# A change to a kernel

A Trainium2 kernel in raw Bass. Each change is traced through the code before it is run; then its result is given, and at the end why.

## The inputs

From the reference program:

~~~python
D_MODEL = 1024
BATCH = 1
SEQ = 2048
DEPTH = 1
DEC_BATCH = 8
DEC_SEQ = 1
PAST_LEN = 2048
PAGE_SIZE = 128
HEAD_DIM = 64
N_HEADS = 8
D_ATT = N_HEADS * HEAD_DIM
D_CONV = D_MODEL - D_ATT
D_MIX = D_ATT + D_CONV
DILATED_CFGS = ((128, 1), (512, 4), (2048, 16))
WIN_MAX = max(w for w, _ in DILATED_CFGS)
ATT_BLK = 128
CONV_W = 31
NUM_BUCKETS = 32
MAX_DISTANCE = WIN_MAX
N_GROUPS = 4
EXPERTS_PER_GROUP = 8
N_EXPERTS = N_GROUPS * EXPERTS_PER_GROUP
TOP_K = 2
D_EXPERT = 512
EXPERT_BLK = 128
EPS = 1e-6
NEG_INF = -1e30
D_IN = 3 * D_ATT + 2 * D_CONV
kernel_name = 'hybrid_dilated_attn_conformer_conv_hmoe_step'
_drawn_inputs = setup_inputs
def setup_inputs(seed: int = 0) -> dict:
    key = jax.random.key(seed)
    ks = jax.random.split(key, 26)
    nrm = lambda k, s, sc: jax.random.normal(k, s, jnp.float32) * sc
    D = D_MODEL
    return {
        'x_prompt': nrm(ks[0], (BATCH, SEQ, D), 1.0),
        'x_sample': nrm(ks[1], (DEC_BATCH, DEC_SEQ, D), 1.0),
        'cache_k': nrm(ks[2], (DEPTH, DEC_BATCH, WIN_MAX, N_HEADS, HEAD_DIM), 1.0),
        'cache_v': nrm(ks[3], (DEPTH, DEC_BATCH, WIN_MAX, N_HEADS, HEAD_DIM), 1.0),
        'state_conv': nrm(ks[4], (DEPTH, DEC_BATCH, CONV_W - 1, D_CONV), 0.5),
        'c_prompt': nrm(ks[5], (BATCH, D), 1.0),
        'c_sample': nrm(ks[6], (DEC_BATCH, D), 1.0),
        'rel_bias': nrm(ks[7], (NUM_BUCKETS, N_HEADS), 0.1),
        'w_ada': nrm(ks[8], (DEPTH, D, 6 * D), 0.5 * D ** -0.5),
        'b_ada': nrm(ks[9], (DEPTH, 6 * D), 0.01),
        'g_norm1': 1.0 + nrm(ks[10], (DEPTH, D), 0.01),
        'w_in': nrm(ks[11], (DEPTH, D, D_IN), D ** -0.5),
        'conv_w': nrm(ks[12], (DEPTH, CONV_W, D_CONV), CONV_W ** -0.5),
        'conv_b': nrm(ks[13], (DEPTH, D_CONV), 0.01),
        'ln_g': 1.0 + nrm(ks[14], (DEPTH, D_CONV), 0.01),
        'ln_b': nrm(ks[15], (DEPTH, D_CONV), 0.01),
        'w_out': nrm(ks[16], (DEPTH, D_MIX, D), D_MIX ** -0.5),
        'g_norm2': 1.0 + nrm(ks[17], (DEPTH, D), 0.01),
        'w_router_group': nrm(ks[18], (DEPTH, D, N_GROUPS), D ** -0.5),
        'b_router_group': nrm(ks[19], (DEPTH, N_GROUPS), 0.01),
        'w_router_expert': nrm(ks[20], (DEPTH, D, N_EXPERTS), D ** -0.5),
        'b_router_expert': nrm(ks[21], (DEPTH, N_EXPERTS), 0.01),
        'w_expert_gate': nrm(ks[22], (DEPTH, N_EXPERTS, D, D_EXPERT), D ** -0.5),
        'w_expert_up': nrm(ks[23], (DEPTH, N_EXPERTS, D, D_EXPERT), D ** -0.5),
        'w_expert_down': nrm(ks[24], (DEPTH, N_EXPERTS, D_EXPERT, D), D_EXPERT ** -0.5),
        'g_final': 1.0 + nrm(ks[25], (D,), 0.01),
    }
def setup_inputs(seed=0):
    import zlib
    import numpy as np
    out = dict(_drawn_inputs(seed))
    spreads = {}
    factors = {'rel_bias': 8.0,
     'b_ada': 3.798,
     'g_norm1': 5.799,
     'conv_b': 8.0,
     'ln_g': 8.0,
     'ln_b': 8.0,
     'g_norm2': 7.69,
     'b_router_group': 8.0,
     'b_router_expert': 15.304,
     'g_final': 32.063}
    for name, (base, spread) in spreads.items():
        noise = np.random.default_rng([zlib.crc32(name.encode()), seed]).standard_normal(out[name].shape)
        drawn = base * np.exp(spread * noise) if base else spread * noise
        out[name] = jnp.asarray(drawn.astype(out[name].dtype))
    for name, factor in factors.items():
        out[name] = (out[name] * factor).astype(out[name].dtype)
    return out
~~~

## The kernel

This version passes the check below. Parts that the changes do not touch are left out, as marked.

~~~python
from contextlib import ExitStack
import math
import numpy as np
import concourse.bass as bass
import concourse.mybir as mybir
from concourse.alu_op_type import AluOpType as ALU
F32 = mybir.dt.float32
F32R = mybir.dt.float32r
I32 = mybir.dt.int32
U32 = mybir.dt.uint32
ACT = mybir.ActivationFunctionType
AX = mybir.AxisListType
ds = bass.ds
P = 128
SEQ = 2048
DEC = 8
D = 1024
KD = D // P
HEADS = 8
DH = 64
DATT = HEADS * DH
DCONV = D - DATT
KC = DCONV // P
DIN = 3 * DATT + 2 * DCONV
TAPS = 31
# ... lines 26 to 28 left out
BUCKETS = 32
GROUPS = 4
PER = 8
NEXP = GROUPS * PER
DEXP = 512
KF = DEXP // P
# ... lines 35 to 38 left out
ROWS = SEQ + DEC
CAP = (ROWS + P - 1) // P * P
MAXBLK = NEXP + (2 * ROWS) // P + 1
VEC = 384
NUMW = DATT + 2 * HEADS
def t5_bucket(dist):
    n = np.maximum(np.asarray(dist), 0)
    half = BUCKETS // 2
# ... lines 47 to 49 left out
def constant_columns():
# ... lines 51 to 73 left out
    parts["lower"] = np.tile((np.arange(NEXP)[None, :] < np.arange(NEXP)[:, None]).reshape(1, -1), (P, 1))
# ... lines 75 to 86 left out
    at, cols = {}, []
    n = 0
    for name, a in parts.items():
        at[name] = (n, a.shape[1])
        cols.append(np.asarray(a, np.float32))
        n += a.shape[1]
    return at, np.ascontiguousarray(np.concatenate(cols, axis=1))
def decoder_step(nc, t, const_at, stop_after=99):
    with ExitStack() as whole:
        def persistent(name, shape, dt=F32):
            return whole.enter_context(nc.sbuf_tensor(name, shape, dt))
        K = persistent("K", [P, t["constants"].shape[1]])
        def const(name, rows=P):
            n, w = const_at[name]
            return K[0:rows, n:n + w]
# ... lines 102 to 143 left out
    def sem(name):
        mine.append(nc.alloc_semaphore(name))
        return mine[-1]
# ... lines 147 to 151 left out
def setup_and_modulation(nc, t, dr, const, K, state, WIN_SB):
    NCH = 6 * D // 512
    with ExitStack() as ctx:
        def sb(name, shape, dt=F32):
            return ctx.enter_context(nc.sbuf_tensor(name, shape, dt))
        def ps(name, shape):
            return ctx.enter_context(nc.psum_tensor(name, shape, F32))
        sem = stage_semaphores(nc, ctx)
        CN = sb("CN", [P, D])
# ... lines 161 to 167 left out
        VE = sb("VE", [HEADS, 3 * VEC])
        Z = sb("Z", [P, NEXP * CAP // P], I32)
        TP = ps("TP0", [P, KD, P])
        MP = ps("MP0", [P, 2, 512])
        BP = ps("BP0", [P, 4, 512])
# ... lines 173 to 181 left out
        with nc.Block() as block:
# ... lines 183 to 228 left out
            def _(dve):
# ... lines 230 to 234 left out
                for b in range(3):
                    last = nc.vector.tensor_copy(VE[:, b * VEC:(b + 1) * VEC], BP[0:HEADS, b, 0:VEC])
# ... lines 237 to 244 left out
            def _(pe):
                pe.wait_ge(consts_in, 16)
                pe.wait_ge(silu_ready, 1)
                for k in range(KD):
                    last = nc.tensor.transpose(TP[:, k], CN[:, k * P:(k + 1) * P], const("ident"))
# ... lines 250 to 265 left out
def input_projection(nc, t, dr, const, WIN_SB):
    with ExitStack() as ctx:
        def sb(name, shape, dt=F32):
            return ctx.enter_context(nc.sbuf_tensor(name, shape, dt))
        def ps(name, shape):
            return ctx.enter_context(nc.psum_tensor(name, shape, F32))
        sem = stage_semaphores(nc, ctx)
# ... lines 273 to 277 left out
        CW, TAPW = sb("CW", [TAPS + 1, DCONV]), sb("TAPW", [P, KC, TAPS + 1])
        GEXT = sb("GEXT", [P, KC, TAPS - 1 + P])
        CONV = sb("CONV", [P, KC, P])
        TP = ps("TP1", [P, KD, P])
        PJ = ps("PJ", [P, 5, 512])
        GT = ps("GT", [P, KC, P])
        mods_in, gain_ready, taps_in = sem("mods_in"), sem("gain_ready"), sem("taps_in")
        taps_psum, taps_ready, ext_zero = sem("taps_psum"), sem("taps_ready"), sem("ext_zero")
        x_in, ssq_ready, ms_ready, rstd_ready = sem("x_in"), sem("ssq_ready"), sem("ms_ready"), sem("rstd_ready")
# ... lines 287 to 297 left out
        with nc.Block() as block:
            @block.sync
            def _(sp):
                for n, which in enumerate((1, 0)):
                    dst = (GAIN, SHIFT)[n]
# ... lines 303 to 436 left out
            def _(pe):
                pe.wait_ge(taps_in, 32)
                for c in range(KC):
                    last = nc.tensor.transpose(GT[:, c, 0:TAPS + 1], CW[:, c * P:(c + 1) * P], const("ident")[0:TAPS + 1, 0:TAPS + 1])
# ... lines 441 to 446 left out
                        mm = nc.tensor.transpose(TP[:, k], H[:, k * P:(k + 1) * P], const("ident"))
# ... lines 448 to 458 left out
                        mm = nc.tensor.transpose(GT[:, c], GLU[:, c * P:(c + 1) * P], const("ident"))
# ... lines 460 to 474 left out
def prompt_attention(nc, t, dr, const):
# ... lines 476 to 486 left out
    HH = HEADS // 2
    branch = [s[1] for s in segments for _ in range(s[2])]
    width = [s[0] for s in segments for _ in range(s[2])]
    shape = [(branch[g], width[g - 1] if g else 0, width[g], width[g + 1] if g + 1 < BLOCKS else 0) for g in range(BLOCKS)]
# ... lines 491 to 505 left out
    with ExitStack() as ctx:
        def sb(name, shape, dt=F32):
            return ctx.enter_context(nc.sbuf_tensor(name, shape, dt))
        def ps(name, shape):
            return ctx.enter_context(nc.psum_tensor(name, shape, F32))
        sem = stage_semaphores(nc, ctx)
# ... lines 512 to 532 left out
        with nc.Block() as block:
            @block.sync
            def _(sp):
# ... lines 536 to 539 left out
                def load(g, seg, j):
                    nk, b, _, r, n = seg
                    n1 = n(j)
                    own, first = (n1 * P, (n1 - nk + 1) * P) if isinstance(n1, int) else (sp.snap(n1 * P), sp.snap((n1 - nk + 1) * P))
# ... lines 544 to 563 left out
            def _(pool):
# ... lines 565 to 575 left out
                def store(g, seg, j):
                    nk, b, _, r, n = seg
                    n1 = n(j)
                    first = pool.snap(n1 * P) if not isinstance(n1, int) else n1 * P
# ... lines 580 to 587 left out
                for n, seg in enumerate(segments):
                    last = seg[2] - 1 if n == len(segments) - 1 else seg[2]
# ... lines 590 to 635 left out
            def _(act):
                def take_probs(g, nk):
                    for u in range(2):
                        act.wait_ge(p_turned, g * 4 + (u + 1) * 2 // nk)
                        nc.scalar.copy(PTS[:, u], TB[u][:]).then_inc(first_pt, 1)
# ... lines 641 to 653 left out
                def take_rows(g):
                    act.wait_ge(pv_done, g + 1)
                    wait(act, o_out, g * 16)
                    nc.scalar.copy(O[:], OP[:]).then_inc(o_taken, 1)
# ... lines 658 to 667 left out
            def _(pe):
# ... lines 669 to 671 left out
                        mm = nc.tensor.transpose(TQ[:, h], QN[:, h * P:(h + 1) * P], const("ident"))
                    mm.then_inc(q_turned, 1)
                def turn_k(g, nk, u):
                    if u == 0:
                        pe.wait_ge(k_in, g * 16 + 16)
                    for n in range(4):
                        pair, k = u * HH // nk + n // nk, n % nk
                        mm = nc.tensor.transpose(TB[u][:, n], KN[:, k, pair * P:(pair + 1) * P], const("ident"))
# ... lines 680 to 693 left out
                        mm = nc.tensor.transpose(TB[u % 2][:, n], PR[head // HH][:, head % HH, k * P:(k + 1) * P], const("ident"))
                    mm.then_inc(p_turned, 2 // nk)
                def values(g, nk, u):
# ... lines 697 to 700 left out
                    for n in range(4):
                        head, k = u * 4 // nk + n // nk, n % nk
                        cols = slice(head // 2 * P, head // 2 * P + P)
# ... lines 704 to 706 left out
                def round_(g, b, before, nk, behind):
# ... lines 708 to 716 left out
                    for n, u in enumerate(range(max(units - 2, 0), units)):
# ... lines 718 to 731 left out
def decode_mixers(nc, t, dr, const, state):
# ... lines 733 to 735 left out
    with ExitStack() as ctx:
        def sb(name, shape, dt=F32):
            return ctx.enter_context(nc.sbuf_tensor(name, shape, dt))
        def ps(name, shape):
            return ctx.enter_context(nc.psum_tensor(name, shape, F32))
        sem = stage_semaphores(nc, ctx)
        R = sb("DROWS", [DEC, 4, DATT])
# ... lines 743 to 746 left out
        P0, P8 = sb("P0", [BH, 1]), sb("P8", [DEC, HEADS])
        PTD, PB, OM = sb("PTD", [P, 3, BH]), sb("PB", [P, 3, HEADS]), sb("OM", [HEADS, DATT])
        ROW, ATT, A0 = sb("ROW", [1, DATT]), sb("ATT", [DEC, DATT]), sb("A0", [DEC, DATT])
        ST, CWR = sb("ST", [4 * TS, 2, DCONV]), sb("CWR", [4 * TS, DCONV])
        WL, CB, LG, LB = sb("WL", [DEC, DCONV]), sb("CB", [DEC, DCONV]), sb("LGD", [DEC, DCONV]), sb("LBD", [DEC, DCONV])
        CVN, BS, MV, VE, RS, TH = sb("CVN", [DEC, DCONV]), sb("BSD", [DEC, 6]), sb("MVD", [DEC, 2]), sb("VED", [DEC, 1]), sb("RSD", [DEC, 1]), sb("THD", [DEC, DCONV])
        MIX = sb("MIXD", [DEC, D])
        STP, PTP, OD, OR, CP = ps("STP", [BH, 3, P]), ps("PTP", [P, 3, BH]), ps("OD", [HEADS, DATT]), ps("OR", [P, DATT]), ps("CP", [DEC, DCONV])
        rows_in, conv_in, k_in, v_in = sem("rows_in"), sem("conv_in"), sem("dk_in"), sem("dv_in")
        mul_done, red_done, s_turned, s0_done, n0_out, n0_in = sem("mul_done"), sem("red_done"), sem("s_turned"), sem("s0_done"), sem("n0_out"), sem("n0_in")
        step, exp_ready, p0_ready, p0_out, p8_in = sem("softmax_step"), sem("dexp_ready"), sem("p0_ready"), sem("p0_out"), sem("p8_in")
        p_turned, ptd_ready, pb_ready, od_done, om_ready, or_done, row_ready, row_out, att_in = (sem("p_turned"), sem("ptd_ready"), sem("pb_ready"), sem("od_done"),
                                                                                               sem("om_ready"), sem("or_done"), sem("row_ready"), sem("row_out"), sem("att_in"))
        row_free = sem("row_free")
        cstep, conv_sum, var_ready, rs_ready, th_ready, mix_ready, mix_out, state_out = (sem("cstep"), sem("conv_sum"), sem("var_ready"), sem("rs_ready"), sem("th_ready"),
                                                                                        sem("mix_ready"), sem("mix_out"), sem("state_out"))
        with nc.Block() as block:
            @block.sync
            def _(sp):
                sp.dma_start(R[:], dr["dec"].rearrange("n b c -> b n c")).then_inc(rows_in, 16)
                with sp.Fori(0, DEC) as b:
                    sp.wait_ge(red_done, b + 1)
                    sp.dma_start(QB[:], dr["dec"][0, ds(b, 1), :].to_broadcast([P, DATT])).then_inc(k_in, 16)
                    for n, dil in enumerate(DILATIONS):
                        keys = t["cache_k"][ds(b, 1), (WIN - P * dil) * DATT:].rearrange("a (p x) -> (a p) x", p=P)[:, 0:DATT]
                        sp.dma_start(CK[:, n], keys).then_inc(k_in, 16)
                with sp.Fori(0, DEC) as b:
                    sp.wait_ge(od_done, b + 1)
                    for n, dil in enumerate(DILATIONS):
                        vals = t["cache_v"][ds(b, 1), (WIN - P * dil) * DATT:].rearrange("a (p x) -> (a p) x", p=P)[:, 0:DATT]
                        sp.dma_start(CV[:, n], vals).then_inc(v_in, 16)
            @block.gpsimd
            def _(pool):
                pool.dma_start(t["new_conv_sample"][:, 0:(TS - 1) * DCONV], t["state_conv"][:, DCONV:]).then_inc(state_out, 16)
                pool.dma_start(t["new_conv_sample"][:, (TS - 1) * DCONV:], dr["dec"][3]).then_inc(state_out, 16)
                for b in range(4):
                    pool.dma_start(CWR[b * TS:(b + 1) * TS, :], t["conv_w"][0, 0:TS, :]).then_inc(conv_in, 16)
                pool.dma_start(ST[:], t["state_conv"].rearrange("b (w c) -> (b w) c", w=TS).rearrange("(n r) c -> r n c", n=2)).then_inc(conv_in, 16)
                for dst, src in ((WL, t["conv_w"][0, TS:TAPS, :]), (CB, t["conv_b"]), (LG, t["ln_g"]), (LB, t["ln_b"])):
                    pool.dma_start(dst[:], src.to_broadcast([DEC, DCONV])).then_inc(conv_in, 16)
# ... lines 787 to 798 left out
                with pool.Fori(0, DEC) as b:
                    pool.wait_ge(row_ready, b + 1)
                    pool.dma_start(dr["mix"][ds(b, 1), 0:DATT], ROW[:]).then_inc(row_out, 16)
                    pool.wait_ge(row_out, b * 16 + 16)
                    pool.sem_inc(row_free, 1)
                pool.wait_ge(row_out, 16 * DEC)
                pool.dma_start(ATT[:], dr["mix"][:, 0:DATT]).then_inc(att_in, 16)
                pool.wait_ge(mix_ready, 2)
                pool.dma_start(dr["mix"], MIX[:]).then_inc(mix_out, 16)
                pool.wait_ge(mix_out, 16)
                pool.wait_ge(state_out, 32)
            @block.scalar
            def _(act):
                act.wait_ge(cstep, 8)
                nc.scalar.activation(TH[:], CVN[:], ACT.Tanh, scale=0.5).then_inc(th_ready, 1)
                act.wait_ge(step, 4)
                nc.scalar.activation(PE_[:], SS[:], ACT.Exp, bias=NMD[:], scale=1.0, accum_out=LD[:]).then_inc(exp_ready, 1)
            @block.vector
            def _(dve):
                dve.sem_inc(red_done, 1)
                dve.wait_ge(rows_in, 16)
                nc.vector.tensor_tensor(QK0[:], R[:, 0], R[:, 1], ALU.mult).then_inc(mul_done, 1)
                dve.wait_ge(mul_done, 1)
                nc.vector.tensor_reduce(S0[:], QK0[:].rearrange("b (h e) -> b h e", e=DH), AX.X, ALU.add).then_inc(s0_done, 1)
                dve.wait_ge(conv_in, 16 * 9)
                nc.vector.tensor_tensor(ST[:], ST[:], CWR[:, None, :].to_broadcast([4 * TS, 2, DCONV]), ALU.mult).then_inc(cstep, 1)
# ... lines 825 to 835 left out
                nc.vector.tensor_scalar(CVN[:], CVN[:], MV[:, 0:1], RS[:], ALU.subtract, ALU.mult).then_inc(cstep, 1)
# ... lines 837 to 842 left out
                with dve.Fori(0, DEC) as b:
                    dve.wait_ge(k_in, b * 64 + 64)
                    nc.vector.tensor_tensor(TMP[:], CK[:], QB[:, None, :].to_broadcast([P, 3, DATT]), ALU.mult).then_inc(mul_done, 1)
                    dve.wait_ge(mul_done, b + 2)
                    nc.vector.tensor_reduce(SC[:, :, ds(b * HEADS, HEADS)], TMP[:].rearrange("p n (h e) -> p n h e", e=DH), AX.X, ALU.add).then_inc(red_done, 1)
# ... lines 848 to 864 left out
                with dve.Fori(0, DEC) as b:
                    dve.wait_ge(od_done, b + 1)
                    nc.vector.tensor_copy(PB[:], PTD[:, :, ds(b * HEADS, HEADS)]).then_inc(pb_ready, 1)
# ... lines 868 to 874 left out
                nc.vector.tensor_tensor(A0[:].rearrange("b (h e) -> b h e", e=DH), R[:, 2].rearrange("b (h e) -> b h e", e=DH),
                                        P8[:, :, None].to_broadcast([DEC, HEADS, DH]), ALU.mult).then_inc(step, 1)
# ... lines 877 to 879 left out
            def _(pe):
                pe.sem_inc(od_done, 1)
                pe.sem_inc(row_free, 1)
# ... lines 883 to 888 left out
                    mm = nc.tensor.transpose(STP[:, n], SC[:, n], const("ident"))
# ... lines 890 to 892 left out
                    mm = nc.tensor.transpose(PTP[:, n], SS[:, n * P:(n + 1) * P], const("ident")[0:BH, 0:BH])
# ... lines 894 to 902 left out
def output_projection_and_routing(nc, t, dr, const, state):
# ... lines 904 to 910 left out
    def there(tile, last=TILES):
# ... lines 912 to 919 left out
    with ExitStack() as ctx:
        def sb(name, shape, dt=F32):
            return ctx.enter_context(nc.sbuf_tensor(name, shape, dt))
        def ps(name, shape):
            return ctx.enter_context(nc.psum_tensor(name, shape, F32))
        sem = stage_semaphores(nc, ctx)
# ... lines 926 to 931 left out
        BS, MV, VE, RS, Y, TH = sb("BS3", [P, 6]), sb("MV3", [P, 2]), sb("VE3", [P, 1]), sb("RS3", [P, 1]), sb("Y3", [P, DCONV]), sb("TH3", [P, DCONV])
# ... lines 933 to 944 left out
        weights_in, mods_in, gain_ready, preset = sem("w3_in"), sem("mods3_in"), sem("gain3_ready"), sem("preset")
        br_in, cc_in, x_in = sem("br_in"), sem("cc_in"), sem("x3_in")
# ... lines 947 to 957 left out
        with nc.Block() as block:
            @block.sync
            def _(sp):
                for n, (dst, part) in enumerate(((GATE, 2), (GAIN, 4), (SHIFT, 3))):
                    sp.dma_start(dst[:, 0], dr["mod"][DEC:DEC + 1, part * D:(part + 1) * D].to_broadcast([P, D])).then_inc(mods_in, 16)
                    sp.dma_start(dst[0:DEC, 1], dr["mod"][0:DEC, part * D:(part + 1) * D]).then_inc(mods_in, 16)
                sp.dma_start(G2[:], t["g_norm2"].to_broadcast([P, D])).then_inc(mods_in, 16)
                sp.dma_start(LNG[:], t["ln_g"].to_broadcast([P, DCONV])).then_inc(mods_in, 16)
                sp.dma_start(LNB[:], t["ln_b"].to_broadcast([P, DCONV])).then_inc(mods_in, 16)
                sp.dma_start(BR[:, 0:GROUPS], t["b_router_group"].to_broadcast([P, GROUPS])).then_inc(mods_in, 16)
                sp.dma_start(BR[:, GROUPS:], t["b_router_expert"].to_broadcast([P, NEXP])).then_inc(mods_in, 16)
                def load(i, row):
                    if not isinstance(i, int):
                        sp.sem_inc(loading, 1)
                    sp.dma_start(NB[:], dr["num"].rearrange("b s c -> s b c")[ds(row, P)]).then_inc(br_in, 16)
                    sp.dma_start(ST[:], dr["stat"].rearrange("b s c -> s b c")[ds(row, P)]).then_inc(br_in, 16)
                    sp.dma_start(CC[:], dr["conv"].rearrange("(c p) s -> p c s", p=P)[:, :, ds(row, P)]).then_inc(cc_in, 16)
                def round_(i):
# ... lines 976 to 985 left out
                    if there(i):
                        n = rows_of(i)
                        src = t["x_sample"][:, 0] if n == DEC else t["x_prompt"][0, ds(row, P)]
# ... lines 989 to 1091 left out
            def _(dve):
# ... lines 1093 to 1138 left out
                def route(i):
                    at = [0]
                    def step(ins):
                        at[0] += 1
                        ins.then_inc(rstep, 1)
                        dve.wait_ge(rstep, i * RST + at[0])
# ... lines 1145 to 1156 left out
                    nc.vector.tensor_tensor(DV[:], V8[:, 1:2], V8[:, 0:1], ALU.subtract).then_inc(gap_ready, 1)
                    step(nc.vector.max_index(I8[:], V8[:], L8[:]))
                    assert at[0] == RST
                def choose(i):
                    nc.vector.tensor_copy(I2[:], I8[:, 0:2]).then_inc(cstep, 1)
                    dve.wait_ge(cstep, i * 5 + 1)
                    stt(EID[:], GF[:].to_broadcast([P, 2]), float(PER), I2[:], ALU.mult, ALU.add).then_inc(cstep, 1)
                    dve.wait_ge(cstep, i * 5 + 2)
                    nc.vector.tensor_tensor(OH[:], const("iota")[:, None, :].to_broadcast([P, 2, NEXP]), EID[:, :, None].to_broadcast([P, 2, NEXP]), ALU.is_equal).then_inc(cstep, 1)
# ... lines 1166 to 1174 left out
                    nc.vector.tensor_copy(state["weight"][:, ds(i, 1)] if not isinstance(i, int) else state["weight"][:, i:i + 1], W1[:, None, :]).then_inc(w_done, 1)
                    nc.vector.tensor_copy(state["expert"][:, ds(i, 1)] if not isinstance(i, int) else state["expert"][:, i:i + 1], EID[:, None, :]).then_inc(w_done, 1)
                def rank(i, rows):
                    dve.wait_ge(rank_done, i + 1)
                    nc.vector.tensor_tensor(CNT[0:rows], CNT[0:rows], A[0:rows], ALU.add).then_inc(counted, 1)
                    nc.vector.tensor_tensor(RSEL[:], OH[:], RP[:, None, :].to_broadcast([P, 2, NEXP]), ALU.mult).then_inc(kstep, 1)
# ... lines 1181 to 1183 left out
                    nc.vector.tensor_copy(state["rank"][:, ds(i, 1)] if not isinstance(i, int) else state["rank"][:, i:i + 1], R2[:, None, :]).then_inc(kstep, 1)
# ... lines 1185 to 1211 left out
            def _(pe):
# ... lines 1213 to 1217 left out
                        mm = nc.tensor.transpose(CP[:, c], CC[:, c], const("ident"))
# ... lines 1219 to 1226 left out
                        mm = nc.tensor.transpose(TPS[:, k], MIX[:, k * P:(k + 1) * P], const("ident"))
                    mm.then_inc(mix_turned, 1)
                def project(i):
# ... lines 1230 to 1232 left out
                    for n in range(D // 512):
                        for k in range(KD):
                            mm = nc.tensor.matmul(OP[:, n * 512:(n + 1) * 512], MT[:, k], WO[:, k, n * 512:(n + 1) * 512], start=k == 0, stop=k == KD - 1)
                    mm.then_inc(proj_done, 1)
                def logits(i):
                    pe.wait_ge(h2_ready, i + 1)
                    for k in range(KD):
                        mm = nc.tensor.transpose(HPS[:, k], H2[:, k * P:(k + 1) * P], const("ident"))
# ... lines 1241 to 1244 left out
                    for k in range(KD):
                        mm = nc.tensor.matmul(LP[:], H2T[:, k], WR[:, k], start=k == 0, stop=k == KD - 1)
# ... lines 1247 to 1252 left out
                    nc.tensor.matmul(RP[:], const("before", rows), A[0:rows], start=True, stop=False)
# ... lines 1254 to 1271 left out
def experts(nc, t, dr, const, state):
    with ExitStack() as ctx:
        def sb(name, shape, dt=F32):
            return ctx.enter_context(nc.sbuf_tensor(name, shape, dt))
        def ps(name, shape):
            return ctx.enter_context(nc.psum_tensor(name, shape, F32))
# ... lines 1278 to 1285 stand in the diff
        LO = [sb(f"LO{n}", [P, KD * DEXP], F32R) for n in range(3)]
        HALF = KD * DEXP // 2
# ... lines 1288 to 1297 stand in the diff
        step, table_ready = sem("table_step"), sem("table_ready")
        def tables(dve):
            at = [0]
            def then(ins):
                at[0] += 1
                ins.then_inc(step, 1)
                dve.wait_ge(step, at[0])
            then(nc.vector.tensor_tensor(CMP[:], state["count"][:, :, None].to_broadcast([P, NEXP, 16]),
                                         const("thresholds")[:, None, :].to_broadcast([P, NEXP, 16]), ALU.is_gt))
            then(nc.vector.tensor_reduce(NBLK[:], CMP[:], AX.X, ALU.add))
            then(nc.vector.tensor_scalar(NBLK[:], NBLK[:], 1.0, None, ALU.add))
            then(nc.vector.tensor_tensor(LOW[:], const("lower").rearrange("p (a b) -> p a b", b=NEXP), NBLK[:, None, :].to_broadcast([P, NEXP, NEXP]), ALU.mult))
            then(nc.vector.tensor_reduce(START[:], LOW[:], AX.X, ALU.add))
            then(nc.vector.tensor_tensor(END[:], START[:], NBLK[:], ALU.add))
            then(nc.vector.tensor_copy(table[:, 0:NEXP], START[:]))
            nc.vector.tensor_copy(table[:, NEXP:], END[:]).then_inc(table_ready, 1)
            dve.wait_ge(table_ready, 1)
        def destinations(dve):
            at = [7]
            def then(ins):
                at[0] += 1
                ins.then_inc(step, 1)
                dve.wait_ge(step, at[0])
            expert = state["expert"][:].rearrange("p t n -> p (t n)")
            then(nc.vector.tensor_tensor(SEL[:], const("iota")[:, None, :].to_broadcast([P, ALLT * 2, NEXP]),
                                         expert[:, :, None].to_broadcast([P, ALLT * 2, NEXP]), ALU.is_equal))
            then(nc.vector.tensor_tensor(SEL[:], SEL[:], START[:, None, :].to_broadcast([P, ALLT * 2, NEXP]), ALU.mult))
            then(nc.vector.tensor_reduce(BASE[:], SEL[:], AX.X, ALU.add))
            then(nc.vector.scalar_tensor_tensor(out=state["dest"][:].rearrange("p t n -> p (t n)"), in0=BASE[:], scalar=float(P),
                                                in1=state["rank"][:].rearrange("p t n -> p (t n)"), op0=ALU.mult, op1=ALU.add))
        def bounds(engine, e):
            first = engine.value_load(table[0:1, ds(e, 1)], min_val=0, max_val=MAXBLK)
            end = engine.value_load(table[0:1, ds(e + NEXP, 1)], min_val=1, max_val=MAXBLK)
            return first, end
        def first_and_last(engine, e):
            first, end = bounds(engine, e)
            return first, engine.snap(end - 1)
        raw = [w[:].rearrange("p k n -> p (k n)") for w in (W1, W3, W2)]
        come = (w1_in, w3_in, w2_in)
        with nc.Block() as block:
            @block.sync
            def _(sp):
# ... lines 1340 to 1352 stand in the diff
                    pool.wait_ge(x_turned, b + 1)
                    pool.sem_inc(fetching, 1)
                    pool.indirect_dma_start(XG[:], None, dr["h2"], bass.IndirectOffsetOnAxis(ap=IDX[:].bitcast(U32), axis=0)).then_inc(x_in, 16)
                pool.wait_ge(table_ready, 1)
                with pool.Fori(0, NEXP) as e:
                    first, end = bounds(pool, e)
                    with pool.Fori(first, end) as b:
                        slot = nc.s_assert_within(pool.snap(e * CAP + (b - first) * P), 0, NEXP * CAP - P,
                                                  skip_runtime_bounds_check_because="an expert's blocks stay inside its CAP slots")
                        pool.dma_start(IDX[:], dr["slot"][ds(slot, P), :]).then_inc(idx_in, 16)
                        pool.wait_ge(idx_in, b * 16 + 16)
                        gather(b)
                        pool.wait_ge(x_in, b * 16 + 16)
                blocks = pool.value_load(table[0:1, 2 * NEXP - 1:2 * NEXP], min_val=1, max_val=MAXBLK)
                gather(blocks)
# ... lines 1368 to 1406 stand in the diff
                    with act.If(last > first):
                        with act.Fori(first, last) as b:
                            block_(b, lambda n: None)
                    block_(last, lambda n: upper(n, e + 1))
# ... lines 1411 to 1500 stand in the diff
            return ctx.enter_context(nc.sbuf_tensor(name, shape, dt))
        sem = stage_semaphores(nc, ctx)
        GATE, GF = sb("GATE6", [P, 2, D]), sb("GF6", [P, D])
# ... lines 1504 to 1507 left out
        x_in, y1_in, y2_in, out_out = ([sem(f"{n}6_{p}") for p in range(2)] for n in ("x_in", "y1_in", "y2_in", "out_out"))
# ... lines 1509 to 1512 left out
        def weight(tile, n, rows):
            return state["weight"][0:rows, ds(tile, 1), n:n + 1].rearrange("p a n -> p (a n)")
        with nc.Block() as block:
            @block.sync
            def _(sp):
                for p in range(2):
                    sp.dma_start(X[:, p], dr["x2"][p * P:(p + 1) * P]).then_inc(x_in[p], 16)
                sp.dma_start(GATE[:, 0], dr["mod"][DEC:DEC + 1, 5 * D:].to_broadcast([P, D])).then_inc(mods_in, 16)
                sp.dma_start(GATE[0:DEC, 1], dr["mod"][0:DEC, 5 * D:]).then_inc(mods_in, 16)
                sp.dma_start(GF[:], t["g_final"].to_broadcast([P, D])).then_inc(mods_in, 16)
                with sp.Fori(0, PAIRS - 1) as i:
                    for p in range(2):
                        row, ahead = sp.snap((i * 2 + p) * P), sp.snap((i * 2 + p + 2) * P)
                        sp.wait_ge(sum_ready, i * 2 + p + 1)
                        sp.dma_start(X[:, p], dr["x2"][ds(ahead, P)]).then_inc(x_in[p], 16)
                        sp.wait_ge(out_ready, i * 2 + p + 3)
                        sp.dma_start(t["y_prompt"][ds(row, P)], OUT[:, p]).then_inc(out_out[p], 16)
                sp.wait_ge(sum_ready, TILES - 1)
                sp.dma_start(X[0:DEC, 0], dr["x2"][SEQ:]).then_inc(x_in[0], 16)
# ... lines 1532 to 1539 left out
            def _(pool):
                def fetch(p, tile, rows):
                    pool.tensor_copy(DST[:, p], state["dest"][:, ds(tile, 1)].rearrange("p a n -> p (a n)")).then_inc(dst_ready, 1)
                    pool.wait_ge(dst_ready, tile + 1)
                    pool.sem_inc(fetching, 1)
                    for n, (y, come) in enumerate(((Y1, y1_in), (Y2, y2_in))):
                        pool.indirect_dma_start(y[0:rows, p], None, dr["y"], bass.IndirectOffsetOnAxis(ap=DST[0:rows, p, n:n + 1], axis=0)).then_inc(come[p], 16)
# ... lines 1547 to 1563 left out
            def _(act):
                for p in range(2):
                    act.sem_inc(out_out[p], 16)
                def first(i, p, tile, rows):
# ... lines 1568 to 1586 left out
            def _(dve):
                dve.sem_inc(out_ready, 2)
                def add(i, p, tile, rows, which):
# ... lines 1590 to 1596 left out
                    dve.wait_ge(x_in[p], i * 16 + 16)
# ... lines 1598 to 1634 left out
    for name, shape in OUTPUTS.items():
# ... lines 1636 to 1646 left out
~~~

## The check

Each version is built for the chip and then run in the instruction-level simulator with its race detector on. The run must end, and the outputs must be finite and agree with the reference within bounds. A version can fail by a data race, a semaphore race, a deadlock, NaN or inf, wrong values, a read of memory that it has not written, or a refusal by the build. The simulator fills memory that was never written with NaN and refuses most reads of bytes that still belong to an earlier tile.

## Change 1, to the kernel above

~~~diff
--- before.py
+++ after.py
@@ -1278,8 +1278,6 @@
         sem = stage_semaphores(nc, ctx)
         W1, W3, W2 = sb("W1E", [P, KD, DEXP]), sb("W3E", [P, KD, DEXP]), sb("W2E", [P, KF, D])
         fetching = sem("fetching")
-        NOROWS = sb("NOROWS", [P, D])
-        norows_set, norows_out = sem("norows_set"), sem("norows_out")
         IDX, XG, XH, XL = sb("IDX", [P, 1], I32), sb("XG", [P, D]), sb("XH", [P, KD, P], F32R), sb("XL", [P, KD, P], F32R)
         S, G, GH, GL, Y = sb("SE", [P, DEXP]), sb("GE5", [P, DEXP]), sb("GH", [P, KF, P], F32R), sb("GL", [P, KF, P], F32R), sb("YE", [P, D])
         HI = [sb(f"HI{n}", [P, KD * DEXP], F32R) for n in range(3)]
@@ -1288,10 +1286,11 @@
         hi_ready, lo_ready = ([sem(f"{x}_ready{n}") for n in range(3)] for x in ("hi", "lo"))
         xh_ready, gh_ready = sem("xh_ready"), sem("gh_ready")
         XP, AP_, BP, GP, YP = ps("XP", [P, KD, P]), ps("AE", [P, DEXP]), ps("BE5", [P, DEXP]), ps("GP", [P, KF, P]), ps("YP", [P, D])
-        w1_in, w3_in, w2_in, idx_in, x_in = sem("gate_w_in"), sem("up_w_in"), sem("down_w_in"), sem("idx_in"), sem("xg_in")
-        x_turned, xt_ready, a_done, b_done, s_ready, g_ready, g_turned, gt_ready, y_done, y_right, y_left, y_out = (
-            sem("x_turned"), sem("xt_ready"), sem("a_done"), sem("b_done"), sem("s_ready"), sem("g_ready"), sem("g_turned"), sem("gt_ready"), sem("y_done"),
-            sem("y_right"), sem("y_left"), sem("yrows_out"))
+        w1_in, w3_in, w2_in = ([sem(f"{x}_w_in{half}") for half in range(2)] for x in ("gate", "up", "down"))
+        idx_in, x_in = sem("idx_in"), sem("xg_in")
+        x_turned, xl_ready, a_done, b_done, s_ready, g_ready, g_turned, gl_ready, y_done, y_taken, y_out = (
+            sem("x_turned"), sem("xl_ready"), sem("a_done"), sem("b_done"), sem("s_ready"), sem("g_ready"), sem("g_turned"), sem("gl_ready"), sem("y_done"),
+            sem("y_taken"), sem("yrows_out"))
         table = state["blocks"]
         CMP, NBLK, LOW, START, END = sb("CMP", [P, NEXP, 16]), sb("NBLK", [P, NEXP]), sb("LOW", [P, NEXP, NEXP]), sb("START", [P, NEXP]), sb("END", [P, NEXP])
         SEL, BASE = sb("SEL", [P, ALLT * 2, NEXP]), sb("BASE", [P, ALLT * 2])
@@ -1340,13 +1339,18 @@
                 w1, w3 = (t[n][0].rearrange("e (k p) f -> e p k f", p=P) for n in ("w_expert_gate", "w_expert_up"))
                 w2 = t["w_expert_down"][0].rearrange("e (k p) d -> e p k d", p=P)
                 weights = ((W1, w1, w1_in), (W3, w3, w3_in), (W2, w2, w2_in))
+                def half_of(ap, half):
+                    k = ap.shape[1] // 2
+                    return ap[:, half * k:half * k + k]
                 for dst, src, come in weights:
-                    sp.dma_start(dst[:], src[0]).then_inc(come, 16)
+                    for half in range(2):
+                        sp.dma_start(half_of(dst[:], half), half_of(src[0], half)).then_inc(come[half], 16)
                 with sp.Fori(1, NEXP) as e:
                     split = sp.snap(e * 2)
                     for n, (dst, src, come) in enumerate(weights):
-                        sp.wait_ge(lo_ready[n], split)
-                        sp.dma_start(dst[:], src[ds(e, 1)].rearrange("a p k f -> (a p) k f")).then_inc(come, 16)
+                        for half in range(2):
+                            sp.wait_ge(lo_ready[n], sp.snap(split - 1) if half == 0 else split)
+                            sp.dma_start(half_of(dst[:], half), half_of(src[ds(e, 1)].rearrange("a p k f -> (a p) k f"), half)).then_inc(come[half], 16)
             @block.gpsimd
             def _(pool):
                 def gather(b):
@@ -1368,39 +1372,37 @@
             @block.scalar
             def _(act):
                 act.sem_inc(y_out, 16)
-                act.sem_inc(y_left, 1)
+                act.sem_inc(y_taken, 2)
                 act.wait_ge(table_ready, 1)
                 blocks = act.value_load(table[0:1, 2 * NEXP - 1:2 * NEXP], min_val=1, max_val=MAXBLK)
                 def take_x(b):
                     act.wait_ge(x_turned, b + 2)
                     nc.scalar.copy(XH[:], XP[:]).then_inc(xh_ready, 1)
                 def upper(n, e):
-                    act.wait_ge(come[n], e * 16 + 16)
                     for half in range(2):
+                        act.wait_ge(come[n][half], e * 16 + 16)
                         cols = slice(half * HALF, half * HALF + HALF)
                         nc.scalar.copy(HI[n][:, cols], raw[n][:, cols]).then_inc(hi_ready[n], 1)
-                for n in range(3):
-                    upper(n, 0)
+                upper(0, 0)
                 take_x(0)
-                act.wait_ge(norows_set, 1)
-                with act.Fori(blocks, MAXBLK) as b:
-                    act.dma_start(dr["y"][ds(act.snap(b * P), P)], NOROWS[:]).then_inc(norows_out, 16)
+                upper(1, 0)
+                upper(2, 0)
                 def block_(b, split):
                     row = act.snap(b * P)
                     act.wait_ge(a_done, b + 2)
                     nc.scalar.activation(S[:], AP_[:], ACT.Silu).then_inc(s_ready, 1)
                     split(0)
-                    act.wait_ge(g_turned, b + 1)
-                    nc.scalar.copy(GH[:], GP[:]).then_inc(gh_ready, 1)
+                    for half in range(2):
+                        act.wait_ge(g_turned, b * 2 + half + 1)
+                        nc.scalar.copy(GH[:, half * 2:half * 2 + 2], GP[:, half * 2:half * 2 + 2]).then_inc(gh_ready, 1)
                     take_x(b + 1)
                     split(1)
-                    act.wait_ge(y_done, b + 2)
                     act.wait_ge(y_out, b * 16 + 16)
-                    nc.scalar.copy(Y[:, 0:D // 2], YP[:, 0:D // 2]).then_inc(y_left, 1)
-                    act.wait_ge(y_left, b + 2)
-                    act.wait_ge(y_right, b + 2)
+                    for half in range(2):
+                        act.wait_ge(y_done, b * 2 + half + 3)
+                        nc.scalar.copy(Y[:, half * 512:half * 512 + 512], YP[:, half * 512:half * 512 + 512]).then_inc(y_taken, 1)
+                    act.wait_ge(y_taken, b * 2 + 4)
                     act.dma_start(dr["y"][ds(row, P)], Y[:]).then_inc(y_out, 16)
-                    act.sem_inc(norows_out, 16)
                     split(2)
                 with act.Fori(0, NEXP - 1) as e:
                     first, last = first_and_last(act, e)
@@ -1411,90 +1413,105 @@
                 first, end = bounds(act, NEXP - 1)
                 with act.Fori(first, end) as b:
                     block_(b, lambda n: None)
-                act.wait_ge(norows_out, MAXBLK * 16)
                 act.wait_ge(y_out, blocks * 16 + 16)
-                act.sem_inc(y_left, 1)
             @block.vector
             def _(dve):
-                dve.sem_inc(y_right, 1)
-                nc.vector.memset(NOROWS[:], 0.0).then_inc(norows_set, 1)
                 tables(dve)
-                destinations(dve)
-                def lower(n, e, halves=(0, 1)):
-                    for half in halves:
+                def lower(n, e):
+                    for half in range(2):
                         dve.wait_ge(hi_ready[n], e * 2 + half + 1)
                         cols = slice(half * HALF, half * HALF + HALF)
                         nc.vector.tensor_tensor(LO[n][:, cols], raw[n][:, cols], HI[n][:, cols], ALU.subtract).then_inc(lo_ready[n], 1)
                 def rest_x(b):
                     dve.wait_ge(xh_ready, b + 1)
-                    nc.vector.tensor_tensor(XL[:], XP[:], XH[:], ALU.subtract).then_inc(xt_ready, 1)
+                    nc.vector.tensor_tensor(XL[:], XP[:], XH[:], ALU.subtract).then_inc(xl_ready, 1)
                 def block_(b, split):
-                    split(0, (0,))
                     dve.wait_ge(s_ready, b + 1)
                     dve.wait_ge(b_done, b + 2)
-                    nc.vector.tensor_tensor(G[:], S[:], BP[:], ALU.mult).then_inc(g_ready, 1)
-                    dve.wait_ge(gh_ready, b + 1)
-                    nc.vector.tensor_tensor(GL[:], GP[:], GH[:], ALU.subtract).then_inc(gt_ready, 1)
+                    for half in range(2):
+                        cols = slice(half * 256, half * 256 + 256)
+                        nc.vector.tensor_tensor(G[:, cols], S[:, cols], BP[:, cols], ALU.mult).then_inc(g_ready, 1)
+                    for half in range(2):
+                        pair = slice(half * 2, half * 2 + 2)
+                        dve.wait_ge(gh_ready, b * 2 + half + 1)
+                        nc.vector.tensor_tensor(GL[:, pair], GP[:, pair], GH[:, pair], ALU.subtract).then_inc(gl_ready, 1)
                     rest_x(b + 1)
-                    split(0, (1,))
-                    split(1, (0, 1))
-                    dve.wait_ge(y_done, b + 2)
-                    dve.wait_ge(y_out, b * 16 + 16)
-                    nc.vector.tensor_copy(Y[:, D // 2:], YP[:, D // 2:]).then_inc(y_right, 1)
-                    split(2, (0, 1))
-                for n in range(3):
-                    lower(n, 0)
+                    for n in range(3):
+                        split(n)
+                lower(0, 0)
                 rest_x(0)
+                lower(1, 0)
+                lower(2, 0)
+                destinations(dve)
                 with dve.Fori(0, NEXP - 1) as e:
                     first, last = first_and_last(dve, e)
                     with dve.If(last > first):
                         with dve.Fori(first, last) as b:
-                            block_(b, lambda n, halves: None)
-                    block_(last, lambda n, halves: lower(n, e + 1, halves))
+                            block_(b, lambda n: None)
+                    block_(last, lambda n: lower(n, e + 1))
                 first, end = bounds(dve, NEXP - 1)
                 with dve.Fori(first, end) as b:
-                    block_(b, lambda n, halves: None)
+                    block_(b, lambda n: None)
             @block.tensor
             def _(pe):
-                for s in (x_turned, a_done, b_done, y_done):
-                    pe.sem_inc(s, 1)
-                def turn_x(b):
-                    pe.wait_ge(x_in, b * 16 + 16)
+                for s, n in ((x_turned, 1), (a_done, 1), (b_done, 1), (y_done, 2)):
+                    pe.sem_inc(s, n)
+                def turn_x(ks):
+                    for k in ks:
+                        mm = nc.tensor.transpose(XP[:, k], XG[:, k * P:(k + 1) * P], const("ident"))
+                    return mm
+                def turn_g(half):
+                    for k in (half * 2, half * 2 + 1):
+                        mm = nc.tensor.transpose(GP[:, k], G[:, k * P:(k + 1) * P], const("ident"))
+                    mm.then_inc(g_turned, 1)
+                def into_hidden(out, x, w, n, first=False, last=False):
                     for k in range(KD):
-                        mm = nc.tensor.transpose(XP[:, k], XG[:, k * P:(k + 1) * P], const("ident"))
-                    mm.then_inc(x_turned, 1)
+                        mm = nc.tensor.matmul(out, x[:, k], w[n][:, k * DEXP:(k + 1) * DEXP], start=first and k == 0, stop=last and k == KD - 1)
+                    return mm
+                def into_rows(half, g, w, ks, first=False, last=False):
+                    for k in ks:
+                        mm = nc.tensor.matmul(YP[:, half * 512:half * 512 + 512], g[:, k], w[2][:, k * D + half * 512:k * D + half * 512 + 512],
+                                              start=first and k == ks[0], stop=last and k == ks[-1])
+                    return mm
                 pe.wait_ge(table_ready, 1)
-                def products(out, x, k, n, cols, first, last):
-                    hi, lo = x
-                    for at, (a, w) in enumerate(((hi, HI[n]), (lo, HI[n]), (hi, LO[n]))):
-                        mm = nc.tensor.matmul(out, a[:, k], w[:, cols], start=first and at == 0, stop=last and at == 2)
-                    return mm
-                turn_x(0)
+                pe.wait_ge(x_in, 16)
+                turn_x(range(KD)).then_inc(x_turned, 1)
                 with pe.Fori(0, NEXP) as e:
                     first, end = bounds(pe, e)
                     with pe.Fori(first, end) as b:
+                        pe.wait_ge(hi_ready[0], e * 2 + 2)
+                        pe.wait_ge(xh_ready, b + 1)
+                        into_hidden(AP_[:], XH, HI, 0, first=True)
+                        pe.wait_ge(xl_ready, b + 1)
+                        into_hidden(AP_[:], XL, HI, 0)
                         pe.wait_ge(lo_ready[0], e * 2 + 2)
-                        pe.wait_ge(xt_ready, b + 1)
-                        for k in range(KD):
-                            mm = products(AP_[:], (XH, XL), k, 0, slice(k * DEXP, (k + 1) * DEXP), k == 0, k == KD - 1)
-                        mm.then_inc(a_done, 1)
+                        into_hidden(AP_[:], XH, LO, 0, last=True).then_inc(a_done, 1)
+                        pe.wait_ge(hi_ready[1], e * 2 + 2)
+                        into_hidden(BP[:], XH, HI, 1, first=True)
+                        into_hidden(BP[:], XL, HI, 1)
                         pe.wait_ge(lo_ready[1], e * 2 + 2)
-                        for k in range(KD):
-                            mm = products(BP[:], (XH, XL), k, 1, slice(k * DEXP, (k + 1) * DEXP), k == 0, k == KD - 1)
-                        mm.then_inc(b_done, 1)
-                        turn_x(b + 1)
-                        pe.wait_ge(g_ready, b + 1)
-                        for k in range(KF):
-                            mm = nc.tensor.transpose(GP[:, k], G[:, k * P:(k + 1) * P], const("ident"))
-                        mm.then_inc(g_turned, 1)
+                        into_hidden(BP[:], XH, LO, 1, last=True).then_inc(b_done, 1)
+                        pe.wait_ge(x_in, b * 16 + 32)
+                        turn_x(range(6))
+                        pe.wait_ge(g_ready, b * 2 + 1)
+                        turn_g(0)
+                        turn_x(range(6, KD)).then_inc(x_turned, 1)
+                        pe.wait_ge(g_ready, b * 2 + 2)
+                        turn_g(1)
+                        pe.wait_ge(hi_ready[2], e * 2 + 2)
+                        pe.wait_ge(y_taken, b * 2 + 2)
+                        pe.wait_ge(gh_ready, b * 2 + 1)
+                        into_rows(0, GH, HI, (0, 1), first=True)
+                        into_rows(1, GH, HI, (0, 1), first=True)
+                        pe.wait_ge(gh_ready, b * 2 + 2)
+                        into_rows(0, GH, HI, (2, 3))
+                        into_rows(1, GH, HI, (2, 3))
+                        pe.wait_ge(gl_ready, b * 2 + 2)
+                        for half in range(2):
+                            into_rows(half, GL, HI, range(KF))
                         pe.wait_ge(lo_ready[2], e * 2 + 2)
-                        pe.wait_ge(gt_ready, b + 1)
-                        pe.wait_ge(y_right, b + 1)
-                        pe.wait_ge(y_left, b + 1)
-                        for n in range(D // 512):
-                            for k in range(KF):
-                                mm = products(YP[:, n * 512:(n + 1) * 512], (GH, GL), k, 2, slice(k * D + n * 512, k * D + n * 512 + 512), k == 0, k == KF - 1)
-                        mm.then_inc(y_done, 1)
+                        for half in range(2):
+                            into_rows(half, GH, LO, range(KF), last=True).then_inc(y_done, 1)
 def combine_and_normalise(nc, t, dr, const, state):
     with ExitStack() as ctx:
         def sb(name, shape, dt=F32):
~~~

### Trace

1. Hunks in order.
 - Declarations: `NOROWS`, `norows_set` and `norows_out` go. `w1_in`, `w3_in`, `w2_in` become pairs. `y_left`/`y_right` become `y_taken`; `xt_ready`/`gt_ready` become `xl_ready`/`gl_ready`.
 - SP: weight loads are split in halves of `W1`, `W3`, `W2`, gated on odd and even `lo_ready[n]`.
 - ACT: `upper` waits per half; the prologue is reordered; the zero fill of `dr["y"]` goes; `GP`→`GH` goes in two halves; ACT now takes both halves of `YP`.
 - DVE: `destinations` moves later; G and GL go in halves; the `YP` copy is gone.
 - PE: products are regrouped; `GP` is transposed in two halves with `XP` transposes between; `y_done` counts two per block.

2. Weight halves. `half_of` on `[P, 8, 512]` takes 4*512 = 2048 columns, and on `W2` 2*1024 = 2048. `HALF` is 8*512//2 = 2048, so both cuts agree. Could SP overwrite a half still being read? At e=1, `sp.snap(split - 1)` is 1: expert 0's LO half 0 has completed, and that subtraction followed `hi_ready[n]` >= 1, so ACT's read is over too. Half 1 waits for 2. At e=31 the values are 61 and 62, against 2*30+1 and 2*30+2. Each half has its own semaphore with one DMA in flight, so `come[n][half]` >= e*16+16 means all its data landed.

3. HI and LO replacement. `split(0)` follows `a_done` >= b+2, raised by the last `LO[0]` product of block b. `split(1)` follows `take_x(b + 1)`, which waits `x_turned` >= b+3. With 1 preset and one increment in the prologue, block 0 raises it to 3, after the BP products. `split(2)` follows both `y_done` waits. DVE's `lower` waits on the new `hi_ready`, so it inherits each of these. This ordering is sound.

4. x path. `gather(1)` needs `x_turned` >= 2, which is the prologue's turn. PE block b waits `x_in` >= b*16+32, the gather of b+1; the last block uses `gather(blocks)`, worth blocks*16+16. `turn_x(range(6))` overwrites `XP` only after PE has waited `xh_ready` and `xl_ready` >= b+1, so both readers of the old x are done. No engine reads `XP` between the two partial turns, because the increment sits on `range(6, KD)`.

5. Y path. `YP` is `[P, 1024]` fp32, 4 KiB, two banks. `y_taken` is preset 2; block 0 waits 2, block 1 waits 4, the two takes of block 0. `y_done` is preset 2; ACT waits 3 and 4 in block 0. ACT reads half 0 while PE may still write half 1, but those are different banks. The start flags of halves 0 and 1 therefore clear separate banks, and the interleaved accumulation keeps its sums. The Y store waits `y_taken` >= b*2+4, and the next copy waits `y_out`.

6. Can the prologue lock up? ACT runs `upper(0, 0)`, then `take_x(0)`, which needs PE's turn; that needs `table_ready` and `x_in` 16. Pool supplies the latter after `tables`, which DVE runs first. DVE's `lower(0, 0)` needs only ACT's first copies. `destinations` still starts at `at = [7]`, after the seven `then` steps of `tables`. In the steady loop, DVE's `lower(2)` waits for ACT, which waits for `y_done`, and PE needs `gl_ready`, issued earlier by DVE. No cycle appears.

7. Removed zero fill. Does a later reader meet unwritten `dr["y"]`? `dest` is START*P plus rank, and the loops over `first` to `end` write each expert's blocks whole. `indirect_dma_start(y[0:rows, p], ...)` indexes `DST[0:rows]`, so only routed rows are named. Rows from `blocks` on stay unwritten, and no printed line names them.

8. `GP` is `ps("GP", [P, KF, P])`: 4*128*4 = 2048 bytes, exactly one bank, on all four quadrants. PE runs `turn_g(0)` into columns 0:256 and raises `g_turned` to 1 in block 0. ACT passes `act.wait_ge(g_turned, b * 2 + half + 1)` and reads `GP[:, 0:2]`. PE meanwhile goes through two `XP` transposes and `pe.wait_ge(g_ready, b * 2 + 2)`, then `turn_g(1)` writes `GP[:, 2:4]`.

9. Does any wait order that write against ACT's read? `g_ready` 2 comes from DVE's second product, which DVE issues right after the first with no wait on `gh_ready`. PE's first `gh_ready` wait stands after `turn_g(1)`. So nothing makes `turn_g(1)` wait for the copy of half 0, nor the copy wait for `turn_g(1)`. The bytes are disjoint, but the Trainium skill's PSUM page says a TensorE write and a ScalarE read in one bank and quadrant collide even at disjoint columns, with wrong data for the reader, and that guarding must go by bank.

10. A second pair lies in the same bank. After `gh_ready` 1, DVE runs `GL[:, pair] = GP - GH` for pair 0, while ACT may read `GP[:, 2:4]` for half 1 once `g_turned` is 2. DVE's first read may also overlap `turn_g(1)`. The same page counts read against read as a collision. The old code turned all of `GP`, then ACT copied all of it, then DVE read it behind `gh_ready`, so each handover was serial.

11. Remaining places. AP is rewritten in block b+1 after `xh_ready`, which ACT raises after the Silu; BP follows `g_ready` b*2+2. GP's reuse in block b+1 is behind `gl_ready` b*2+2. GH and GL are rewritten only behind turns that follow PE's row products. Operands are legal: ACT and DVE read PSUM with at most one PSUM tensor input, and the halves are 4-byte types. SBUF use shrinks by `NOROWS`.

12. Weighing: the semaphore counts, the weight halves and the Y banks hold. What stays open is the one-bank `GP` shared by PE's second transposes, ACT's half copies and DVE's half subtractions, unordered in every block, the first included. Values would be right by bytes, so the expected failure is a report of a PSUM bank conflict; the remaining doubt is whether the race detector judges by bytes alone.

Verdict before the run: it fails with a data race (chance of passing: 30 in 100).

### Result

The version failed with a data race.

~~~text
PsumBankConflict: PSUM bank conflict (core 0): Activation READ(GP) and the earlier PE WRITE(GP) both use PSUM bank 4, partitions 0-31, and nothing orders them: the earlier instruction is PE instruction #3955 and engine Activation is only synchronized with PE instructions through #3951.
Prior Instruction I-5286 :  PE Matmult out=[dt.float32@GP_set+384:[[512, 128], [1, 128]]] in=[dt.float32@K_set:[[4613, 128], [1, 128]], dt.float32@GE5_set+384:[[512, 128], [1, 128]]] start_tensor_calc=True stop_tensor_calc=True is_transpose=True tile_size=(128, 128) tile_position=(0, 0)  update:S[g_turned]++1
Current Instruction I-4795 : ACT TensorCopy wait:S[g_turned]>=R[Activation_tmp_4792] out=[dt.float32r@GH_set:[[512, 128], [1, 256]]] in=[dt.float32@GP_set:[[512, 128], [1, 256]]]  update:S[gh_ready]++1
~~~

## Why change 1 failed

Another version passed the same check. Against the failing version (the hunks that bear on the fault; 4 others are left out):

~~~diff
--- before.py
+++ after.py
@@ -1285,7 +1292,7 @@
         HALF = KD * DEXP // 2
         hi_ready, lo_ready = ([sem(f"{x}_ready{n}") for n in range(3)] for x in ("hi", "lo"))
         xh_ready, gh_ready = sem("xh_ready"), sem("gh_ready")
-        XP, AP_, BP, GP, YP = ps("XP", [P, KD, P]), ps("AE", [P, DEXP]), ps("BE5", [P, DEXP]), ps("GP", [P, KF, P]), ps("YP", [P, D])
+        XP, AP_, BP, GP, YP = ps("XP", [P, KD, P]), ps("AE", [P, DEXP]), ps("BE5", [P, DEXP]), [ps(f"GP{half}", [P, 2, P]) for half in range(2)], ps("YP", [P, D])
         w1_in, w3_in, w2_in = ([sem(f"{x}_w_in{half}") for half in range(2)] for x in ("gate", "up", "down"))
         idx_in, x_in = sem("idx_in"), sem("xg_in")
         x_turned, xl_ready, a_done, b_done, s_ready, g_ready, g_turned, gl_ready, y_done, y_taken, y_out = (
@@ -1373,6 +1380,7 @@
             def _(act):
                 act.sem_inc(y_out, 16)
                 act.sem_inc(y_taken, 2)
+                act.sem_inc(gh_ready, 2)
                 act.wait_ge(table_ready, 1)
                 blocks = act.value_load(table[0:1, 2 * NEXP - 1:2 * NEXP], min_val=1, max_val=MAXBLK)
                 def take_x(b):
@@ -1393,8 +1401,8 @@
                     nc.scalar.activation(S[:], AP_[:], ACT.Silu).then_inc(s_ready, 1)
                     split(0)
                     for half in range(2):
-                        act.wait_ge(g_turned, b * 2 + half + 1)
-                        nc.scalar.copy(GH[:, half * 2:half * 2 + 2], GP[:, half * 2:half * 2 + 2]).then_inc(gh_ready, 1)
+                        act.wait_ge(g_turned, b * 2 + half + 3)
+                        nc.scalar.copy(GH[:, half * 2:half * 2 + 2], GP[half][:]).then_inc(gh_ready, 1)
                     take_x(b + 1)
                     split(1)
                     act.wait_ge(y_out, b * 16 + 16)
@@ -1433,8 +1442,8 @@
                         nc.vector.tensor_tensor(G[:, cols], S[:, cols], BP[:, cols], ALU.mult).then_inc(g_ready, 1)
                     for half in range(2):
                         pair = slice(half * 2, half * 2 + 2)
-                        dve.wait_ge(gh_ready, b * 2 + half + 1)
-                        nc.vector.tensor_tensor(GL[:, pair], GP[:, pair], GH[:, pair], ALU.subtract).then_inc(gl_ready, 1)
+                        dve.wait_ge(gh_ready, b * 2 + half + 3)
+                        nc.vector.tensor_tensor(GL[:, pair], GP[half][:], GH[:, pair], ALU.subtract).then_inc(gl_ready, 1)
                     rest_x(b + 1)
                     for n in range(3):
                         split(n)
@@ -1454,15 +1463,16 @@
                     block_(b, lambda n: None)
             @block.tensor
             def _(pe):
-                for s, n in ((x_turned, 1), (a_done, 1), (b_done, 1), (y_done, 2)):
+                for s, n in ((x_turned, 1), (a_done, 1), (b_done, 1), (g_turned, 2), (y_done, 2)):
                     pe.sem_inc(s, n)
                 def turn_x(ks):
                     for k in ks:
                         mm = nc.tensor.transpose(XP[:, k], XG[:, k * P:(k + 1) * P], const("ident"))
                     return mm
                 def turn_g(half):
-                    for k in (half * 2, half * 2 + 1):
-                        mm = nc.tensor.transpose(GP[:, k], G[:, k * P:(k + 1) * P], const("ident"))
+                    for n in range(2):
+                        k = half * 2 + n
+                        mm = nc.tensor.transpose(GP[half][:, n], G[:, k * P:(k + 1) * P], const("ident"))
                     mm.then_inc(g_turned, 1)
                 def into_hidden(out, x, w, n, first=False, last=False):
                     for k in range(KD):
@@ -1500,10 +1510,10 @@
                         turn_g(1)
                         pe.wait_ge(hi_ready[2], e * 2 + 2)
                         pe.wait_ge(y_taken, b * 2 + 2)
-                        pe.wait_ge(gh_ready, b * 2 + 1)
+                        pe.wait_ge(gh_ready, b * 2 + 3)
                         into_rows(0, GH, HI, (0, 1), first=True)
                         into_rows(1, GH, HI, (0, 1), first=True)
-                        pe.wait_ge(gh_ready, b * 2 + 2)
+                        pe.wait_ge(gh_ready, b * 2 + 4)
                         into_rows(0, GH, HI, (2, 3))
                         into_rows(1, GH, HI, (2, 3))
                         pe.wait_ge(gl_ready, b * 2 + 2)
~~~

`GP` is `ps("GP", [P, KF, P])`: 4 × 128 × 4 = 2048 bytes, one PSUM bank. In a block, `turn_g(0)` ends and raises `g_turned`. ACT's half 0 copy waits only for that, then reads 256 columns from offset 0. PE goes on through `turn_x(range(6, KD))` and `pe.wait_ge(g_ready, b * 2 + 2)`, and `turn_g(1)` writes the same bank.

I-5286 writes `GP_set+384`, the last transpose of `turn_g(1)`; I-4795 is the half 0 copy. Four transposes (XP 6 and 7, GP 2 and 3) lead from #3951, likely the end of `turn_g(0)`, to #3955. DVE issues its second product without waiting on `gh_ready`, so no edge joins write and read.

The deciding rule is on the PSUM page and in the message: two engines in one bank and quadrant must be ordered, even at disjoint columns.

The repair makes `GP` two tensors, `ps(f"GP{half}", [P, 2, P])`, and the copy, subtraction and transpose use `GP[half]`. That cures the overlap provided each tensor has its own bank; the allocator is not printed, the pass suggests it. In the printed lines the 2 added to the `g_turned` and `gh_ready` counts shifts the presets and their waits alike; the hunks left out are not judged.

A chip's result could be harmed: the page measures `PSUM_COLLISION` with wrong data for the reader when the two overlap (this kernel not run on a chip).

The trace in hindsight. The forecast was right. Step 9 decided it: the copy of half 0 and `turn_g(1)` have no order between them, and the guard must go by bank. The message names exactly that pair.

Recounted: `HALF` 2048, `split` 2 at e=1 and 62 at e=31, seven `then` steps, `YP` two banks, `GP` 2048 bytes.

The result settles step 12's doubt: the checker judges by bank, not by bytes alone. Step 10's second pair, DVE's half 0 subtraction beside ACT's half 1 copy, is by the code also an unordered pair in one bank, not shown by the message; the passing version puts the two in different tensors. Step 7's reading of the removed zero fill stays untested by this result.

To carry over. When a handover through one PSUM tensor is cut into halves, check whether both halves lie in one bank. If they do and share a quadrant, the next half's TensorE write and the other engine's read of the first half must still be ordered, one after the other, although the columns differ.
